# A change to a kernel

A Trainium2 kernel in Tile. Each change is traced through the code before it is run; then its result is given, and at the end why.

## The inputs

From the reference program:

~~~python
D_MODEL = 1024
BATCH = 1
SEQ = 256
DEPTH = 2
HEAD_DIM = 64
DIL_GROUPS = ((128, 1), (512, 4), (2048, 16))
HEADS_PER_DIL_GROUP = 4
N_HEADS_A = HEADS_PER_DIL_GROUP * len(DIL_GROUPS)
N_HEADS_B = 6
N_HEADS_C = 6
N_HEADS = N_HEADS_A + N_HEADS_B + N_HEADS_C
MIX_WIDTH = N_HEADS * HEAD_DIM
WIDTH_A = HEADS_PER_DIL_GROUP * HEAD_DIM
WIDTH_B = N_HEADS_B * HEAD_DIM
WIDTH_C = N_HEADS_C * HEAD_DIM
ROPE_DIM = HEAD_DIM // 4
ROPE_THETA = 500000.0
MOBA_BLOCK = 256
MOBA_TOPK = 3
MOBA_QCHUNK = 32
SB_QBLOCK = 128
D_FF = 4 * D_MODEL
N_BRANCHES = 3
NORM_EPS = 1e-6
IN_COLS = 3 * MIX_WIDTH + N_BRANCHES * D_MODEL
GRID_W = 64
CTX_LEN = 256
MIX_WIDTH_2 = D_MODEL
GROUP_WIDTH = MIX_WIDTH_2 // 2
N_Q_HEADS = GROUP_WIDTH // HEAD_DIM
N_KV_HEADS = N_Q_HEADS // 4
KV_WIDTH = N_KV_HEADS * HEAD_DIM
HYENA_WIDTH = GROUP_WIDTH
HYENA_ORDER = 2
HYENA_SHORT_CONV = 3
HYENA_EMB = 33
HYENA_HIDDEN = 64
HYENA_DECAY_TARGET = 1e-2
HYENA_SHORT_DECAY_PCT = 0.3
Q_BLOCK = 128
def setup_inputs(seed=0):
    out = dict(first_inputs(seed))
    for name, value in second_inputs(seed + 1).items():
        if name != "x":
            out[name + "_2"] = value
    return out
def setup_inputs(seed=0):
    import zlib
    import numpy as np
    out = dict(_drawn_inputs(seed))
    spreads = {}
    factors = {'glob_q_norm_2': 8.0,
     'glob_k_norm_2': 8.0,
     'hy_conv_b_2': 2.932,
     'win_q_norm_2': 8.0,
     'win_k_norm_2': 8.0,
     'win_sink_2': 8.0,
     'nat_q_norm_2': 8.0,
     'nat_k_norm_2': 8.0,
     'nat_rpb_2': 36.111}
    for name, (base, spread) in spreads.items():
        noise = np.random.default_rng([zlib.crc32(name.encode()), seed]).standard_normal(out[name].shape)
        drawn = base * np.exp(spread * noise) if base else spread * noise
        out[name] = jnp.asarray(drawn.astype(out[name].dtype))
    for name, factor in factors.items():
        out[name] = (out[name] * factor).astype(out[name].dtype)
    return out
~~~

## The kernel

This version passes the check below. Parts that the changes do not touch are left out, as marked.

~~~python
import math
from contextlib import ExitStack
import numpy as np
import concourse.bass as bass
import concourse.tile as tile
from concourse import mybir
F32 = mybir.dt.float32
F32R = mybir.dt.float32r
AF = mybir.ActivationFunctionType
ALU = mybir.AluOpType
PSUM = bass.MemoryType.PSUM
P = 128
T = 256
D = 1024
NCH = D // P
EPS = 1e-6
NEG = -1e30
def _rope1():
    inv = np.exp(np.float32(-math.log(500000.0)) * np.arange(0, 16, 2, dtype=np.float32) / np.float32(16)).astype(np.float32)
    ang = np.arange(T, dtype=np.float32)[:, None] * inv[None, :]
    cos, sin = np.cos(ang).T.astype(np.float32), np.sin(ang).T.astype(np.float32)
    c, s = np.ones((P, T), np.float32), np.zeros((P, T), np.float32)
    for h in (0, 64):
        c[h:h + 8], c[h + 8:h + 16] = cos, cos
        s[h:h + 8], s[h + 8:h + 16] = -sin, sin
    return c, s
def _consts1():
# ... lines 28 to 30 left out
    g = [causal & (q - k <= 128), causal & ((q - k) % 4 == 0), causal & ((q - k) % 16 == 0)]
    add = lambda m: np.where(m, 0.0, NEG).astype(np.float32)
    a0 = np.concatenate([add(m[:P, :P]) for m in g], 1)
    a1 = np.concatenate([add(m[P:]) for m in g], 1)
# ... lines 35 to 40 left out
    parts = {
        "ident": np.eye(P, dtype=np.float32),
        "mean": np.full((P, P), 1.0 / D, np.float32),
        "tri": tri,
# ... lines 45 to 51 left out
MAGIC = 12582912.0
SIN = [(-1.0) ** i / math.factorial(2 * i + 1) for i in range(10)]
TWO_PI = (6.28125, 0.0019353071795864769)
HYPOS = 33
SHUF8 = [i ^ 8 if i < 16 else i for i in range(32)]
QK_A = [("q", 0), ("q", 1), ("q", 2), ("q", 3), ("q", 4), ("q", 5), ("k", 0), ("k", 1), ("k", 2), ("k", 3), ("k", 4), ("k", 5)]
QK_B = [("q", 6), ("q", 7), ("k", 6), ("k", 7), ("q", 8), ("k", 8)]
QK_C = [("q", 9), ("q", 10), ("k", 9), ("k", 10), ("q", 11), ("k", 11)]
QK_ORDER = QK_A + QK_B + QK_C
GATE_ORDER = [b * 8 + 2 * i + j for i in range(4) for b in range(3) for j in range(2)]
HYPOS = 33
PERM = np.concatenate([np.arange(64) + 64 * h for p in range(4) for h in (p, p + 4)])
def _consts2():
    t = np.arange(T)
    row, col = (t // 64).astype(np.float32), (t % 64).astype(np.float32)
    inv = (np.float32(10000.0) ** (-np.arange(16, dtype=np.float32) / np.float32(16))).astype(np.float32)
    ang = np.concatenate([row[:, None] * inv, col[:, None] * inv], -1)
    cos, sin = np.cos(ang).T.astype(np.float32), np.sin(ang).T.astype(np.float32)
# ... lines 70 to 79 left out
def _hyena_consts():
    n = T
    lin = np.linspace(0.0, 1.0, n, dtype=np.float32)
    w = np.float32(2.0 * math.pi) * np.arange(n, dtype=np.float32)[:, None] / np.float32(n)
    f = np.linspace(1e-4, 15, 16, dtype=np.float32)[None, :]
    z = np.concatenate([lin[:, None], np.cos(f * w), -np.sin(f * w)], -1).astype(np.float32)
    deltas = np.linspace(math.log(1e-2) / 1.5, math.log(1e-2) / 0.3, 512, dtype=np.float32)
    decay = np.exp(-lin[:, None] * np.abs(deltas)).astype(np.float32)
    decb = decay[:P].copy()
    decb[0] = 0.0
    th = math.pi / 256
    t = np.arange(n, dtype=np.float64)[:, None]
    j = np.arange(P, dtype=np.float64)[None, :]
    ft = np.concatenate([np.cos(th * t * 2 * j), np.cos(th * t * (2 * j + 1)), np.sin(th * t * 2 * j), np.sin(th * t * (2 * j + 1))], 1)
    ft[:, 256] = 0.0
    nyq = np.stack([np.cos(math.pi * t[:, 0]), 0 * t[:, 0]], 1)
    sh = t + 0.5
    ce, co, se, so = np.cos(th * sh * 2 * j), np.cos(th * sh * (2 * j + 1)), np.sin(th * sh * 2 * j), np.sin(th * sh * (2 * j + 1))
# ... lines 98 to 100 left out
    for m in (ce, se, co, so):
# ... lines 102 to 104 left out
        g.append(m.T * wt)
    f32 = lambda v: np.ascontiguousarray(v, np.float32)
    return {"hz": f32(z.T), "dec": f32(np.concatenate([decay[:P], decay[P:], decb], 1)),
            "hft": f32(np.concatenate([ft[:P], ft[P:]], 1)), "hny": f32(np.concatenate([nyq[:P], nyq[P:]], 1)), "hfw": f32(fwd), "hgi": f32(np.concatenate(g, 1))}
_C2 = {**_consts2(), **_hyena_consts()}
SHUF1 = [i ^ 1 for i in range(32)]
def _fm_tiles(w):
    k, f = w.shape
    return w.reshape(k // P, P, f // P, P).transpose(2, 1, 0, 3).reshape(f // P, P, k)
def _tm_tiles(w, n, m=2):
    f = w.shape[1]
    return w.reshape(NCH // m, m, P, f // n, n).transpose(3, 0, 2, 1, 4).reshape(f // n, NCH // m, P, m * n)
def _layout(inputs):
    a = {k: np.asarray(v) for k, v in inputs.items()}
    out = {}
    fm = lambda x: x.T.reshape(NCH, P, -1).transpose(1, 0, 2)
    out["x"], out["ctx"] = fm(a["x"][0]), fm(a["ctx_2"][0])
    qk, vv, gt, oo, uu, dd = [], [], [], [], [], []
    for l in range(2):
        w = a["w_in"][l]
        cols = np.concatenate([np.arange(P) + (0 if t == "q" else 1536) + P * i for t, i in QK_ORDER])
        qk.append(_fm_tiles(w[:, cols]))
        vv.append(_tm_tiles(w[:, 3072:4608], 384))
# ... lines 128 to 134 left out
    out["wo"], out["wu"], out["wd"] = np.stack(oo), np.stack(uu), np.stack(dd)
    col = lambda v: v.reshape(-1, P).T
    out["g1"] = np.concatenate([col(v) for v in (a["norm_mix"][0], a["norm_mlp"][0], a["norm_mix"][1], a["norm_mlp"][1], a["norm_final"])], 1)
    out["c1"] = np.concatenate([_C1[k] for k in C1_ORDER], 1)
    w = a["w_in_2"]
    at = lambda names, sizes: dict(zip(names, np.cumsum((0,) + sizes)))
    off = at(("aq", "ak", "av", "hu", "ag", "hg"), (512, 128, 128, 1536, 512, 512))
    r = lambda t, n, p=False: off[t] + (PERM if p else np.arange(n))
    cols = np.concatenate([r("hu", 1536), r("ak", 256), r("aq", 512, True), r("ag", 512, True), r("hg", 512)])
    out["w2e"] = _fm_tiles(w[0][:, cols])
    off = at(("wq", "wk", "wv", "nq", "nk", "nv", "wg", "ng"), (512, 128, 128, 512, 512, 512, 512, 512))
    cols = np.concatenate([r("wk", 256), r("nk", 512), r("wq", 512, True), r("nq", 512), r("wg", 512, True), r("ng", 512)])
    out["w2o"] = _fm_tiles(w[1][:, cols])
    out["w2v"] = _tm_tiles(w[1][:, r("nv", 512)], T, 4)
    rows = np.concatenate([PERM, np.arange(512) + 512])
    out["wo2"] = np.stack([_fm_tiles(a["w_out_2"][l][rows]) for l in range(2)])
    ada = a["w_ada_2"].reshape(2, NCH, P, 3072)
    out["wada"] = np.stack([ada[0, :, :, :2048], ada[1, :, :, :2048], ada[:, :, :, 2048:].transpose(1, 2, 0, 3).reshape(NCH, P, 2048)])
    out["cond"] = np.stack([col(a["c_2"][0]), col(a["c_ctx_2"])], -1)
    out["bada"] = np.stack([col(a["b_ada_2"][l]) for l in range(2)], 1)
    pair = lambda v: np.concatenate([v, v])[:, None]
    hv = [col(a["norm_g_2"][0]), col(a["norm_g_2"][1])]
    hv += [pair(a[n][0]) for n in ("glob_q_norm_2", "glob_k_norm_2", "win_q_norm_2", "win_k_norm_2", "nat_q_norm_2", "nat_k_norm_2")]
    hv += [np.broadcast_to(a["win_sink_2"][0][[0, 4, 1, 5, 2, 6, 3, 7]], (P, 8))]
    cw = np.concatenate([a["hy_conv_w_2"][0], a["hy_conv_b_2"]], 0)
    hv += [cw.reshape(4, 12, P).transpose(2, 1, 0).reshape(P, 48)]
    out["g2"] = np.concatenate(hv, 1)
    hm = np.zeros((64, 131), np.float32)
    hm[:33, :64] = a["hy_w1_2"][0]
    hm[:, 64:128] = a["hy_w2_2"][0]
    hm[:, 128], hm[:, 129], hm[:, 130] = a["hy_b1_2"][0], a["hy_b2_2"][0], a["hy_freq_2"][0]
    out["hm"], out["hw3"] = hm, a["hy_w3_2"][0]
    out["skip"] = np.broadcast_to(a["hy_skip_2"][0].reshape(1, 1024), (P, 1024))
    t = np.arange(T)
    row, cl = t // 64, t % 64
    c0 = np.clip(cl - 8, 0, 48)[:, None]
    ok = (cl[None, :] >= c0) & (cl[None, :] < c0 + 16)
    ri = row[None, :] - row[:, None] + 7
    ci = np.clip(cl[None, :] - cl[:, None] + 15, 0, 30)
    bias = np.where(ok[None], a["nat_rpb_2"][0][:, ri, ci], np.float32(NEG))
    out["rpb"] = bias.reshape(8, 2, P, T).transpose(0, 2, 1, 3).reshape(8, P, 2 * T)
    out.update(_C2)
    return {k: np.ascontiguousarray(v, dtype=np.float32) for k, v in out.items()}
class _K:
    NU = {"u": 36, "v": 16}
    def __init__(self, tc, ctx, ins):
        self.tc, self.nc, self.ins = tc, tc.nc, ins
        pool = lambda n, **kw: ctx.enter_context(tc.tile_pool(name=n, bufs=1, **kw))
        self.res, self.wp, self.up, self.tp = pool("res"), pool("w"), pool("u"), pool("t")
        self.ps = pool("ps", space=PSUM)
        self.log_table, self.tanhs = None, []
    def psum(self, tag="mm"):
        return self.ps.tile([P, 512], F32, name="ps_" + tag, tag=tag, bufs={"mm": 3, "s": 2, "n": 1, "t": 1, "o": 1}[tag])
    def u(self, name, dtype=F32, tag="u"):
        return self.up.tile([P, 512], dtype, name=name, tag=tag, bufs=self.NU[tag])
    def pair(self, name, tag="u"):
        t = self.u(name, F32R, tag)
        return t[:, :T], t[:, T:]
    def t2(self, name, dtype=F32, tag="q"):
        return self.tp.tile([P, 512], dtype, name=name, tag="t2" + tag, bufs={"a": 8, "q": 4, "h": 4}[tag])
    def t1(self, name, cols=T, tag="q"):
        if cols != T:
            return self.tp.tile([P, cols], F32, name=name, tag=f"t{cols}", bufs=24)
        return self.tp.tile([P, T], F32, name=name, tag="t1" + tag, bufs={"a": 2, "q": 4}[tag])
    def tmp(self, name, cols):
        return self.t1(name) if cols == T else self.t2(name)
    def load(self, src, name="c", tag="u"):
        t = self.u(name, tag=tag)
        t = t[:src.shape[0], :src.shape[1]]
        self.nc.sync.dma_start(t, src)
        return t
    def behind(self, ins, after):
        for i in after:
            self.tc.add_manual_dep(ins.ins, i.ins.name, mybir.DependencyInfo(mybir.DependencyClass.NoSync, mybir.DependencyReason.DATA),
                                   reason="order of ScalarE's tables")
        return ins
    def table(self, after=(), name="natural_log_exp_and_others"):
        return self.behind(self.nc.scalar.preload_act_table_set(name), after)
    def split(self, hi, lo, v):
        self.nc.scalar.copy(hi, v)
        self.nc.vector.tensor_sub(lo, v, hi)
    def raw(self, src, n=1024):
        t = self.wp.tile([P, 1024], F32, name="raw", tag="raw", bufs=5)
        self.nc.sync.dma_start(t[:, :n], src)
        return t[:, :n]
    def weights(self, src, n=1024):
        raw = self.raw(src, n)
        hi = self.wp.tile([P, 1024], F32R, name="hi", tag="hi", bufs=3)
        lo = self.wp.tile([P, 1024], F32R, name="lo", tag="lo", bufs=3)
        self.split(hi[:, :n], lo[:, :n], raw)
        return hi, lo
    def mm3(self, out, w, x, start, stop):
        mm = self.nc.tensor.matmul
        (wh, wl), (xh, xl) = w, x
        mm(out, wh, xh, start=start, stop=False)
        mm(out, wh, xl, start=False, stop=False)
        mm(out, wl, xh, start=False, stop=stop)
    def fm(self, out, w, at, acts, start=True, stop=True):
        hi, lo = w
        n = len(acts)
        for c in range(n):
            s = slice((at + c) * P, (at + c + 1) * P)
            self.mm3(out, (hi[:, s], lo[:, s]), acts[c], start and c == 0, stop and c == n - 1)
    def tm(self, srcs, n, h, emit):
        acc = [self.psum() for _ in range(2)]
        for c2, src in enumerate(srcs):
            hi, lo = self.weights(src, 2 * n)
            for t, p in enumerate(acc):
                s = slice(t * P, (t + 1) * P)
                for c in (2 * c2, 2 * c2 + 1):
                    cs = slice((c % 2) * n, (c % 2 + 1) * n)
                    xh, xl = h[c]
                    self.mm3(p[:, :n], (xh[:, s], xl[:, s]), (hi[:, cs], lo[:, cs]), c == 0, c == NCH - 1)
        for t, p in enumerate(acc):
            emit(t, p[:, :n])
    def rsqrt(self, r, v, t):
        nc = self.nc
        nc.vector.tensor_scalar(t, v, EPS, None, op0=ALU.add)
        self.last_ln = nc.scalar.activation(r, t, AF.Ln)
        if self.log_table:
            self.behind(self.last_ln, [self.log_table])
        nc.scalar.activation(r, r, AF.Exp, scale=-0.5)
        nc.vector.tensor_mul(t, t, r)
        nc.vector.scalar_tensor_tensor(t, t, -0.5, r, op0=ALU.mult, op1=ALU.mult)
        nc.vector.scalar_tensor_tensor(r, t, 1.5, r, op0=ALU.add, op1=ALU.mult)
    def acc(self):
        return _Squares(self)
    def rstd(self, acc):
        p = self.psum("n")
        acc.mean(p[:, :T])
        r = self.tp.tile([P, T], F32, name="rstd", tag="rstd", bufs=3)
        self.rsqrt(r, p[:, :T], self.t1("nt"))
        return r
    def sigmoids(self, pairs):
        nc = self.nc
        with self.tc.issue_after(self.last_exp.ins):
            done = [nc.scalar.activation(out, x, AF.Sigmoid) for out, x in pairs]
        self.table(done)
    def exp(self, *args, **kw):
        self.last_exp = self.nc.scalar.activation(*args, **kw)
    def exp_rows(self, sb, mn, scale, src=None):
        ls = self.t1("ls", 1)
        self.exp(sb, sb if src is None else src, AF.Exp, scale=scale, bias=mn, accum_out=ls)
        return ls
class _Squares:
    def __init__(self, k):
        self.k, self.sum = k, k.tp.tile([P, T], F32, name="acc", tag="acc", bufs=2)
    def add(self, c, x, g=1.0):
        nc = self.k.nc
        if c == 0:
            nc.scalar.activation(self.sum, x, AF.Square, scale=g)
            return
        sq = self.k.tp.tile([P, T], F32, name="sq", tag="sq", bufs=2)
        nc.scalar.activation(sq, x, AF.Square, scale=g)
        if c == NCH - 1:
            self.last = sq
        else:
            nc.gpsimd.tensor_add(self.sum, self.sum, sq)
    def mean(self, p):
        for i, a in enumerate((self.sum, self.last)):
            self.k.nc.tensor.matmul(p, self.k.mean, a, start=i == 0, stop=i == 1)
    def mean_tok(self, p, t):
        for i, a in enumerate((self.sum, self.last)):
            self.k.nc.tensor.matmul(p, a[:, t * P:(t + 1) * P], self.k.mean[:, :2], start=i == 0, stop=i == 1)
def _bc(ap, n):
    return ap[:, None, :].to_broadcast([P, n, ap.shape[-1]])
def _v3(t):
    return t.rearrange("p (a b) -> p a b", b=T)
def _half(half):
    return slice(half * 64, half * 64 + 64)
def block1(k, x, first, layers=(0, 1), fill=None):
    nc, ins = k.nc, k.ins
    g1 = k.g1
    def gx(c, gi):
        g = g1[:, gi * 8 + c:gi * 8 + c + 1]
        hi, lo = k.pair("h")
        nc.scalar.activation(hi, x[c], AF.Copy, scale=g)
        nc.vector.scalar_tensor_tensor(lo, x[c], g, hi, op0=ALU.mult, op1=ALU.subtract)
        return hi, lo
    h = [gx(c, 2 * layers[0]) for c in range(NCH)]
    acc = None
    for l in layers:
# ... lines 317 to 323 left out
        def rstd_tok():
            p = k.psum("n")
            for t in range(2):
                acc.mean_tok(p[:, 2 * t:2 * t + 2], t)
            r = k.t1("rtok", 4)
            k.rsqrt(r, p[:, :4], k.t1("ntok", 4))
            return r
        def qk_block(b, rope):
            nonlocal rstd, rtok, acc
            p = k.psum()
            for f in range(2):
                k.fm(p[:, f * T:(f + 1) * T], first.pop() if first else k.weights(ins["wqk"][l, 2 * b + f]), 0, h)
            if acc is None:
                acc = k.acc()
# ... lines 338 to 342 left out
            if rope:
                qs, sh = k.t2("qs"), k.t2("sh")
                nc.vector.tensor_tensor(_v3(qs), _v3(p), _bc(rstd, 2), op=ALU.mult)
                nc.vector.stream_shuffle(sh, qs, SHUF8)
                nc.vector.tensor_tensor(_v3(sh), _v3(sh), _bc(ropes, 2), op=ALU.mult)
                nc.vector.tensor_tensor(_v3(qs), _v3(qs), _bc(ropec, 2), op=ALU.mult)
                nc.vector.tensor_add(out, qs, sh)
            else:
                nc.vector.tensor_tensor(_v3(out), _v3(p), _bc(rstd, 2), op=ALU.mult)
            for f in range(2):
                qkt[QK_ORDER[2 * b + f]] = out[:, f * T:(f + 1) * T]
        def v_group(n):
            def emit(t, p):
                v = k.u("v")[:, :384]
                nc.scalar.activation(v, p, AF.Copy, scale=rtok[:, 2 * t:2 * t + 1])
                vt[n, t] = v
            k.tm([ins["wv"][l, n, i] for i in range(4)], 384, h, emit)
        def pv(o, heads, pT, start, stop):
            for t in range(2):
                for half in range(2):
                    n, off = divmod(heads[half], 6)
                    out, p = (o[_half(half), P * t:T], pT[half][:, T * t:T * t + T - P * t])
                    nc.tensor.matmul(out, vt[n, t][:, off * 64:off * 64 + 64], p, start=start and t == 0, stop=stop and t == 1)
        def softmax_pair(o, hs, masks):
            ng = len(hs[0])
            prob = []
            for qt in range(2):
                nk = (qt + 1) * P
                sbs = [[k.t2("sb", tag="a")] + ([k.t1("sb", tag="a")] if ng * nk > 512 else []) for _ in range(2)]
                prev = [1e30, 1e30]
                per = 512 // nk
                for i, g in enumerate(range(0, ng, per)):
                    n = min(ng - g, per)
                    sp = [k.psum("s") for _ in range(2)]
                    for j in range(n):
                        for half in range(2):
                            hd, ps = hs[half][g + j], _half(half)
                            nc.tensor.matmul(sp[half][:, j * nk:(j + 1) * nk], qkt["q", hd // 2][ps, qt * P:(qt + 1) * P],
                                             qkt["k", hd // 2][ps, :nk], start=True, stop=True)
                    mask = masks[1][i] if qt else masks[0]
                    for half in range(2):
                        mn = k.t1("mn", 1)
# ... lines 385 to 387 left out
                for half in range(2):
# ... lines 389 to 393 left out
                    for s in sb:
                        nc.vector.tensor_scalar(s, s, ls[0], None, op0=ALU.mult)
                    prob.append(sb)
            for g in range(ng):
                pT = []
                for half in range(2):
# ... lines 400 to 403 left out
                    nc.tensor.transpose(tp[:, T:T + P], p1[g // 2][:, g % 2 * T + P:(g % 2 + 1) * T], k.ident)
                    pT.append(k.t2("pT", tag="a"))
                    nc.scalar.copy(pT[half][:, :384], tp[:, :384])
                pv(o, [hs[half][g] for half in range(2)], pT, g == 0, g == ng - 1)
        def stick_pair(o, hds):
# ... lines 409 to 414 left out
            for half in range(2):
                z, e, a = (k.t2(n, tag="a")[:, :384] for n in ("z", "e", "a"))
                nc.vector.scalar_tensor_tensor(z, sps[half][:, :384], 0.125, maskc, op0=ALU.mult, op1=ALU.add)
                nc.scalar.activation(e, z, AF.Abs)
                nc.scalar.activation(e, e, AF.Exp, scale=-1.0)
                nc.scalar.activation(e, e, AF.Ln, bias=1.0)
                nc.vector.scalar_tensor_tensor(e, z, 0.0, e, op0=ALU.max, op1=ALU.add)
                lp = k.psum("s")
# ... lines 423 to 429 left out
        def head_pair(fn, *args):
            o = k.psum("o")
            fn(o, *args)
            hi, lo = k.pair("oT", "v")
            k.split(hi, lo, o[:, :T])
            oT.append((hi, lo))
# ... lines 436 to 452 left out
        for b in range(12):
# ... lines 454 to 456 left out
            gt = k.u("gt")
            nc.vector.tensor_tensor(_v3(gt), _v3(p), _bc(rstd, 2), op=ALU.mult)
            gates[b % 3, b // 3] = gt
        k.sigmoids([(g, g) for _, g in sorted(gates.items(), key=lambda i: i[0][::-1])] + (fill(l, 0) if fill else []))
        mg = []
        for b in range(4):
            ws = [k.weights(ins["wo"][l, 2 * b + f]) for f in range(2)]
            m = k.t2("m")
            for i, (c0, n) in enumerate(((0, 2), (2, 3), (5, 3))):
                p = k.psum(("mm", "s", "mm")[i])
                for f in range(2):
                    k.fm(p[:, f * T:(f + 1) * T], ws[f], c0, oT[c0:c0 + n])
                t = k.t2("mt") if i else m
                nc.vector.tensor_mul(t, p, gates[i, b])
                if i:
                    nc.gpsimd.tensor_add(m, m, t)
            for f in range(2):
                hi, lo = k.pair("mg")
                k.split(hi, lo, m[:, f * T:(f + 1) * T])
                mg.append((hi, lo))
        h = []
        acc = k.acc()
        for c in range(NCH):
            p = k.psum()
            k.fm(p[:, :T], k.weights(ins["wo"][l, 8 + c]), 0, mg)
            nc.vector.tensor_add(x[c], p[:, :T], x[c])
            h.append(gx(c, 2 * l + 1))
            acc.add(c, x[c])
        rs2 = None
        for hf in range(2):
            u = []
            for b in range(8 * hf, 8 * hf + 8):
                p = k.psum()
                for f in range(2):
                    k.fm(p[:, f * T:(f + 1) * T], k.weights(ins["wu"][l, 2 * b + f]), 0, h)
                if rs2 is None:
                    rs2 = k.rstd(acc)
                    nc.vector.tensor_mul(rs2, rs2, rs2)
                    acc = k.acc()
                if fill:
                    fill(l, 1)
                r, uh, ul = k.t2("r"), k.u("uh", F32R, "vu"[hf]), k.u("ul", F32R, "vu"[hf])
                nc.scalar.activation(r, p, AF.Relu)
                nc.vector.tensor_mul(r, r, r)
                k.split(uh, ul, r)
                for f in range(2):
                    s = slice(f * T, (f + 1) * T)
                    u.append((uh[:, s], ul[:, s]))
            if hf:
                h = []
                if l == layers[-1]:
                    acc2 = k.acc()
            for c in range(NCH):
                p = k.psum()
                for q in range(2):
                    k.fm(p[:, :T], k.weights(ins["wd"][l, 2 * hf + q, c]), 0, u[8 * q:8 * q + 8], q == 0, q == 1)
                t = k.t1("dn")
                nc.vector.tensor_mul(t, p[:, :T], rs2)
                nc.vector.tensor_add(x[c], x[c], t)
                if fill:
                    fill(l, 1)
                if hf:
                    if l != layers[-1]:
                        h.append(gx(c, 2 * l + 2))
                    acc.add(c, x[c])
                    if l == layers[-1]:
                        acc2.add(c, x[c], g1[:, 32 + c:33 + c])
    if fill:
        fill(1, 3)
    rf = k.rstd(acc)
    rr = None
    if fill:
        gg = k.res.tile([P, NCH], F32, name="gg")
        nc.vector.tensor_mul(gg, g1[:, 32:40], k.ada[:, 0, 8:16, 0])
        p, v = k.psum("n"), k.t1("nv")
        acc2.mean(p[:, :T])
        nc.vector.tensor_mul(v, p[:, :T], rf)
        nc.vector.tensor_mul(v, v, rf)
        rr = k.tp.tile([P, T], F32, name="rstd", tag="rstd", bufs=3)
        k.rsqrt(rr, v, k.t1("nt"))
        nc.vector.tensor_mul(rr, rr, rf)
        hx = modulate(k, x, lambda c: gg[:, c:c + 1], lambda c: k.ada[:, 0, c, 0:1], rr)
    def finish():
        for c in range(NCH):
            nc.vector.scalar_tensor_tensor(x[c], x[c], g1[:, 32 + c:33 + c], rf, op0=ALU.mult, op1=ALU.mult)
    if fill:
        return hx, finish
    finish()
def ada(k):
    nc, ins, g2 = k.nc, k.ins, k.g2
    sc = k.res.tile([P, NCH, 2], F32, name="sc")
    e = k.res.tile([P, NCH, 2], F32, name="sce")
    b = k.res.tile([P, 2, 24], F32, name="bada")
    out = k.res.tile([P, 2, 24, 2], F32, name="adaT")
    nc.sync.dma_start(sc, ins["cond"])
    nc.sync.dma_start(b, ins["bada"])
    yield [(e, sc)]
    nc.vector.tensor_mul(sc, sc, e)
    groups = [[(l, s) for s in range(4)] for l in range(2)] + [[(l, s) for l in range(2) for s in (4, 5)]]
    for i, group in enumerate(groups):
        ps = k.psum("o")
        for c in range(NCH):
            raws = [k.raw(ins["wada"][i, c, :, 1024 * n:1024 * n + 1024]) for n in range(2)]
            for g in range(4):
                nc.tensor.matmul(ps[32 * g:32 * g + 2, :], sc[:, c, :], raws[g // 2][:, 512 * (g % 2):512 * (g % 2) + 512],
                                 start=c == 0, stop=c == NCH - 1)
            if c < NCH - 1:
                yield
        rows = k.t2("rows")
        nc.gpsimd.memset(rows, 0.0)
        tp = k.psum("o")
        for g in range(4):
            r = slice(32 * g, 32 * g + 2)
            nc.scalar.copy(rows[r, :], ps[r, :])
        for j in range(4):
            nc.tensor.transpose(tp[:, j * P:(j + 1) * P], rows[:, j * P:(j + 1) * P], k.ident)
        tv = tp.rearrange("p (a b) -> p a b", b=P)
        for g, (l, s) in enumerate(group):
            nc.vector.tensor_tensor(out[:, l, 4 * s:4 * s + 4, :], tv[:, :, 32 * g:32 * g + 2],
                                    b[:, l, 4 * s:4 * s + 4, None].to_broadcast([P, 4, 2]), op=ALU.add)
        yield
    for l in range(2):
        v = out[:, l, 8:16, :]
        nc.vector.tensor_scalar(v, v, 1.0, None, op0=ALU.add)
        nc.vector.tensor_tensor(v, v, g2[:, 8 * l:8 * l + 8, None].to_broadcast([P, 8, 2]), op=ALU.mult)
    k.ada = out
def hyena_spectra(k, spec):
# ... lines 584 to 587 left out
    for i in range(2):
        ps = k.psum("s")
        nc.tensor.matmul(ps[:64, :T], hm[:HYPOS, :64] if i == 0 else hm[:, 64:128], h, start=True, stop=True)
        a = k.u("ha")[:64, :T]
        n = k.t1("hn")[:64]
        nc.vector.tensor_scalar(a, ps[:64, :T], hm[:, 128 + i:129 + i], hm[:, 130:131], op0=ALU.add, op1=ALU.mult)
        nc.vector.tensor_scalar(n, a, 1.0 / (2 * math.pi), MAGIC, op0=ALU.mult, op1=ALU.add)
        nc.vector.tensor_scalar(n, n, MAGIC, None, op0=ALU.subtract)
        for part in TWO_PI:
            nc.vector.scalar_tensor_tensor(a, n, -part, a, op0=ALU.mult, op1=ALU.add)
        t, p = k.t1("ht")[:64], k.u("hp")[:64, :T]
        nc.vector.tensor_mul(t, a, a)
        nc.vector.tensor_scalar(p, t, SIN[-1], SIN[-2], op0=ALU.mult, op1=ALU.add)
        for cf in SIN[-3::-1]:
            nc.vector.tensor_mul(p, p, t)
# ... lines 603 to 612 left out
    ny = k.res.tile([P, 4], F32, name="ny")
    nyr = k.res.tile([P, 4], F32R, name="nyr")
# ... lines 615 to 618 left out
    for o in range(2):
        w3 = [k.load(ins["hw3"][:, 512 * (2 * o + d):512 * (2 * o + d) + 512], "w3") for d in range(2)]
        skip = k.load(ins["skip"][:, 512 * o:512 * o + 512], "skip")
        f = {}
        sq = k.t2("fsq", tag="h")
        for t in range(2):
            for d in range(2):
                ps = k.psum("s")
                nc.tensor.matmul(ps, h[:, t * P:(t + 1) * P], w3[d], start=True, stop=True)
                f[d, t] = k.u("f")
                nc.vector.tensor_mul(f[d, t], ps, dec[2 if (d, t) == (1, 0) else t])
                if (d, t) == (0, 0):
                    nc.scalar.activation(sq, f[d, t], AF.Square)
                else:
                    s2 = k.t2("fs2", tag="h")
                    nc.scalar.activation(s2, f[d, t], AF.Square)
                    nc.gpsimd.tensor_add(sq, sq, s2)
                yield
        ps = k.psum("s")
        nc.tensor.matmul(ps, k.ones, sq, start=True, stop=True)
        r = k.u("fr")
        k.rsqrt(r, ps, k.t2("fn", tag="h"))
        yield
        for i, op in enumerate((ALU.add, ALU.subtract)):
            eo = []
            for t in range(2):
                v = k.t2("fv", tag="h")
                hi, lo = k.u("fh", F32R), k.u("fl", F32R)
                nc.vector.tensor_tensor(v, f[0, t], f[1, t], op=op)
# ... lines 648 to 650 left out
            for m in range(2):
                ps = k.psum("s")
                for t in range(2):
                    s = slice(P * (2 * i + m), P * (2 * i + m) + P)
                    k.mm3(ps, (ft[t][0][:, s], ft[t][1][:, s]), eo[t], t == 0, t == 1)
                sp = k.t2("sp", tag="h")
                nc.vector.tensor_mul(sp, ps, r)
                if i == 0:
                    nc.gpsimd.tensor_add(sp, sp, skip)
                nc.sync.dma_start(spec[o][:, 2 * i + m, :], sp)
                if i + m == 0:
                    ny = k.t2("Ny", tag="h")
                    nc.gpsimd.tensor_copy(ny, sp)
                    ps = k.psum("s")
                    for t in range(2):
# ... lines 666 to 671 left out
def context(k):
    nc, ins = k.nc, k.ins
    cx = []
    for c in range(0, NCH, 2):
        t = k.u("cx")
        nc.sync.dma_start(_v3(t), ins["ctx"][:, c:c + 2])
        cx += [t[:, :T], t[:, T:]]
    return cx
def modulate(k, xs, scale, shift, r):
    nc = k.nc
    h = []
    for c in range(NCH):
        t = k.t1("mt")
        nc.vector.scalar_tensor_tensor(t, xs[c], scale(c), r, op0=ALU.mult, op1=ALU.mult)
        hi, lo = k.pair("h")
        nc.scalar.activation(hi, t, AF.Identity, bias=shift(c))
        nc.vector.scalar_tensor_tensor(lo, t, shift(c), hi, op0=ALU.add, op1=ALU.subtract)
        h.append((hi, lo))
    return h
def modnorm(k, xs, l, j):
    acc = k.acc()
    for c in range(NCH):
        acc.add(c, xs[c])
    adc = lambda which: lambda c: k.ada[:, l, 8 * which + c, j:j + 1]
    return modulate(k, xs, adc(1), adc(0), k.rstd(acc))
def block2(k, x, spec):
    nc, ins, g2 = k.nc, k.ins, k.g2
    adc = lambda l, which, c, j: k.ada[:, l, 8 * which + c, j:j + 1]
    gcol = {n: 16 + i for i, n in enumerate(("gq", "gk", "wq", "wk", "nq", "nk"))}
    sink, cwo = 22, 30
    g8 = k.res.tile([P, 22], F32, name="g8")
    nc.vector.tensor_scalar(g8, g2[:, :22], 0.125, None, op0=ALU.mult)
    nsink = k.res.tile([P, 8], F32, name="nsink")
    nc.vector.tensor_scalar(nsink, g2[:, sink:sink + 8], -1.0, None, op0=ALU.mult)
    rope2 = k.load(ins["rope2"], "rope2")
    rc, rs = rope2[:, :T], rope2[:, T:]
    def proj(src, b, hs):
        ws = [k.weights(src[2 * b + f]) for f in range(2)]
        out = []
        for h in hs:
            p = k.psum()
            for f in range(2):
                k.fm(p[:, f * T:(f + 1) * T], ws[f], 0, h)
            out.append(p)
        return out
    def qknorm(p, n, g, rope, eighth, out):
# ... lines 718 to 722 left out
        k.rsqrt(r, mp[:, :n], k.tmp("qn", n))
        gc = (g8 if eighth else g2)[:, gcol[g]:gcol[g] + 1]
        if not rope:
            nc.vector.scalar_tensor_tensor(out, p, gc, r, op0=ALU.mult, op1=ALU.mult)
            return
        sh = k.tmp("qsh", n)
        nc.vector.scalar_tensor_tensor(r, p, gc, r, op0=ALU.mult, op1=ALU.mult)
        nc.vector.stream_shuffle(sh, r, SHUF1)
        nc.vector.tensor_tensor(_v3(sh), _v3(sh), _bc(rs, n // T), op=ALU.mult)
        nc.vector.tensor_tensor(_v3(r), _v3(r), _bc(rc, n // T), op=ALU.mult)
        nc.vector.tensor_add(out, r, sh)
    def silu2(p, tanh):
        out = k.u("sg")
        k.tanhs.append(k.behind(nc.scalar.activation(out, p, AF.Tanh, scale=0.5), [tanh]))
        nc.vector.scalar_tensor_tensor(out, out, 1.0, p, op0=ALU.add, op1=ALU.mult)
        return [out[:, :T], out[:, T:]]
    def values(p):
        vf, out = k.t1("vf"), k.u("vt")
        nc.scalar.copy(vf, p)
        tp = k.psum("n")
        for t in range(2):
            nc.tensor.transpose(tp[:, t * P:(t + 1) * P], vf[:, t * P:(t + 1) * P], k.ident)
        nc.scalar.copy(out[:, :T], tp[:, :T])
        return [out[:, :P], out[:, P:T]]
# ... lines 747 to 789 left out
    def attend_pairs(fn, out, start=0, stop=2):
        for i in range(start, stop):
            os_ = k.u("os", tag="v")
            for f in range(2):
                o = k.psum("o")
                fn(o, 2 * i + f)
                nc.scalar.copy(os_[:, f * T:(f + 1) * T], o[:, :T])
                out.append(os_[:, f * T:(f + 1) * T])
    def gated(o, sg, out):
        y = k.t1("y")
        nc.vector.scalar_tensor_tensor(y, sg, 0.5, o, op0=ALU.mult, op1=ALU.mult)
        hi, lo = k.pair("y")
        k.split(hi, lo, y)
        out.append((hi, lo))
    def project_out(l, y, j, xx, at=0):
        n = len(y)
        for c in range(NCH):
            p = k.psum()
            k.fm(p[:, :T], k.weights(ins["wo2"][l, c, :, at * P:(at + n) * P], n * P), 0, y)
            nc.vector.scalar_tensor_tensor(xx[c], p[:, :T], adc(l, 2, c, j), xx[c], op0=ALU.mult, op1=ALU.add)
    def tables():
        fw, gi = (k.u("fwh", F32R), k.u("fwl", F32R)), [(k.u("gih", F32R), k.u("gil", F32R)) for _ in range(2)]
        k.split(*fw, k.raw(ins["hfw"], 512))
        raw = k.raw(ins["hgi"])
        for i in range(2):
            k.split(*gi[i], raw[:, 512 * i:512 * i + 512])
        return fw, gi
# ... lines 817 to 820 left out
    for s in range(2):
# ... lines 822 to 824 left out
        for b in range(2):
# ... lines 826 to 828 left out
            qs[s] += [q[:, :T], q[:, T:]]
        keys = [kt if s else kt[:, :T]]
        vh = [[v[:, _half(half)] for v in vs[:4 if s else 2]] for half in range(2)]
        attend_pairs(lambda o, pr: attend(o, qs[s][pr], keys, vh), os_[s])
    parts = {}
    def hyena_in(b):
        for s, p in enumerate(proj(ins["w2e"], b, hs)):
            dst = k.u("part")
            parts[s, b // 2, b % 2] = dst
            for f in range(2):
                ch = 2 * b + f
                w = lambda i: g2[:, cwo + 4 * ch + i:cwo + 4 * ch + i + 1]
                a, q = dst[:, f * T:(f + 1) * T], p[:, f * T:(f + 1) * T]
                nc.scalar.activation(a, q, AF.Identity, scale=w(1), bias=w(3))
                nc.vector.scalar_tensor_tensor(a[:, 1:], q[:, :T - 1], w(0), a[:, 1:], op0=ALU.mult, op1=ALU.add)
                nc.vector.scalar_tensor_tensor(a[:, :T - 1], q[:, 1:], w(2), a[:, :T - 1], op0=ALU.mult, op1=ALU.add)
    def hyena_conv(s, o):
        Ae, Ao, Be, Bo, Ny = sp[o]
        sides = []
        for op in (ALU.add, ALU.subtract):
            e = k.t2("he", tag="h")
            for i in range(2):
                z = _v3(parts[s, o, i])
# ... lines 852 to 858 left out
        Y = []
        for cols, ms in ((((0, 0), (1, 2)), (Ae, Be, Ny)), (((1, 3), (0, 1)), (Ao, Bo, Ao))):
# ... lines 861 to 866 left out
            for m0, m1, op in ((ms[0], ms[1], ALU.subtract), (ms[1], ms[2], ALU.add)):
                t0, t1 = k.t2("h0", tag="h"), k.t2("h1", tag="h")
                nc.vector.tensor_mul(t0, zp[0], m0)
                nc.vector.tensor_mul(t1, zp[1], m1)
                nc.gpsimd.tensor_tensor(t0, t0, t1, op=op)
                yh, yl = k.u("Yh", F32R, "v"), k.u("Yl", F32R, "v")
                k.split(yh, yl, t0)
# ... lines 874 to 883 left out
    if finish:
        finish()
    tanh = k.table([k.last_ln], "exp_and_others")
    for b in range(4):
        hyena_in(b)
# ... lines 889 to 898 left out
    for b in range(4):
        for s, p in enumerate(proj(ins["w2e"], 9 + b, hs)):
            for f, g in enumerate(silu2(p, tanh)):
                gated(os_[s][2 * b + f] if b < 2 else parts[s, 2, b - 2][:, f * T:(f + 1) * T], g, ys[s])
    k.log_table = k.table(k.tanhs)
    cx = context(k)
# ... lines 905 to 908 left out
    band = k.load(ins["band"], "band")
    kw, vw = k.u("kw"), [None, None]
    q, sg, os_, kn, vn = {}, [], [], {}, {}
    def queries(b, g, eighth):
        p, = proj(ins["w2o"], b, [hx])
        t = k.u("q")
        qknorm(p, 512, g, eighth, True, t)
        for f in range(2):
            q[2 * (b - 3) + f] = t[:, f * T:(f + 1) * T]
    for b in range(2):
        queries(3 + b, "wq", True)
    for s, p in enumerate(proj(ins["w2o"], 0, hs)):
        qknorm(p[:, :T], T, "wk", s == 1, False, kw[:, (1 - s) * T:(2 - s) * T])
        vw[1 - s] = values(p[:, T:])
    vw = vw[0] + vw[1]
    vh = [[v[:, _half(half)] for v in vw] for half in range(2)]
    attend_pairs(lambda o, pr: attend(o, q[pr], [kw[:, :T], kw[:, T:]], vh, [band, band], 2 * pr), os_)
    def neighbours(o, pr):
        bias = [k.load(ins["rpb"][2 * pr + half], "rpb", "v") for half in range(2)]
        b = pr // 2
        f = slice((pr % 2) * T, (pr % 2 + 1) * T)
        at = [(2 * pr + half) % 4 * 64 for half in range(2)]
        attend(o, q[4 + pr], [kn[b, s][:, f] for s in (1, 0)],
               [[vn[b, s][:, t * T + a:t * T + a + 64] for s in (1, 0) for t in range(2)] for a in at], bias)
    for b in range(2):
        for s, p in enumerate(proj(ins["w2o"], 1 + b, hs)):
# ... lines 935 to 938 left out
        for s in range(2):
            p = k.psum()
            for t in range(2):
                for c in range(NCH):
                    hi, lo = ws[c // 4]
                    cs = slice((c % 4) * T, (c % 4 + 1) * T)
                    xh, xl = hs[s][c]
                    ts = slice(t * P, (t + 1) * P)
                    k.mm3(p[:, t * T:(t + 1) * T], (xh[:, ts], xl[:, ts]), (hi[:, cs], lo[:, cs]), c == 0, c == NCH - 1)
            vn[b, s] = k.u("vn")
            nc.scalar.copy(vn[b, s], p)
        if b == 0:
            attend_pairs(neighbours, os_, 0, 1)
    tanh = k.table([k.last_ln], "exp_and_others")
    attend_pairs(neighbours, os_, 1, 2)
    for b in range(4):
        p, = proj(ins["w2o"], 7 + b, [hx])
        sg += silu2(p, tanh)
    for at in (0, 4):
        y = []
        for c in range(at, at + 4):
            gated(os_[c], sg[c], y)
        project_out(1, y, 0, x, at)
def _program(tc, ins, out, stop=7):
    nc = tc.nc
    with ExitStack() as ctx:
        k = _K(tc, ctx, ins)
        k.table()
        k.g1 = k.res.tile([P, 40], F32, name="g1")
        first = [k.weights(ins["wqk"][0, 0])]
        nc.scalar.dma_start(k.g1, ins["g1"])
        x = [k.res.tile([P, T], F32, name=f"x{c}") for c in range(NCH)]
        for c in range(NCH):
            (nc.scalar if c % 2 else nc.sync).dma_start(x[c], ins["x"][:, c])
        im = k.res.tile([P, 2 * P], F32, name="im")
        nc.scalar.dma_start(im, ins["c1"][:, :2 * P])
        k.ident, k.mean = im[:, :P], im[:, P:]
        k.neg1 = k.res.tile([P, P], F32, name="neg1")
        nc.gpsimd.memset(k.neg1, -1.0)
        bo = k.res.tile([P, 2 * P], F32, name="bo")
        k.g2 = k.res.tile([P, 78], F32, name="g2")
        k.blk, k.ones = bo[:, :P], bo[:, P:]
        dp = ctx.enter_context(tc.tile_pool(name="dp", bufs=1, space=bass.MemoryType.DRAM))
        spec = [dp.tile([P, 5, 512], F32, name=f"spec{o}") for o in range(2)]
        steps, more = ada(k), hyena_spectra(k, spec)
        calls = 0
        def rest():
            yield from steps
            k.hc = modnorm(k, context(k), 0, 1)
            yield from more
        def fill(l, at):
            nonlocal calls
            if at == 0:
                if l == 0:
                    nc.sync.dma_start(bo, ins["blk"])
                    nc.sync.dma_start(k.g2, ins["g2"])
                return next(steps) if l == 0 else []
            if at == 1:
                calls += 1
                if l == 1:
                    next(left, None)
                else:
                    for _ in range(2):
                        next(more, None)
                    if calls % 2:
                        next(steps, None)
            if (l, at) == (1, 3):
                for _ in left:
                    pass
                next(b2)
        left, b2 = rest(), block2(k, x, spec)
        hx = None
        if stop & 3:
            hx = block1(k, x, first, [l for l in range(2) if stop >> l & 1], fill if stop & 4 else None)
        if stop & 4:
            if not stop & 2:
                k.last_exp = nc.scalar.activation(k.neg1[:, :1], k.neg1[:, :1], AF.Copy)
                k.sigmoids(fill(0, 0))
                fill(1, 3)
            for _ in range(1):
                try:
                    b2.send(hx)
                except StopIteration:
                    pass
        for c in range(NCH):
            nc.scalar.dma_start(out[:, c], x[c])
def kernel(**inputs):
    import concourse.bacc as bacc
    from concourse.bass_utils import run_bass_kernel_spmd
    arrays = _layout(inputs)
    nc = bacc.Bacc("TRN2", target_bir_lowering=False, num_devices=1)
    ins = {n: nc.dram_tensor(n, a.shape, mybir.dt.from_np(a.dtype), kind="ExternalInput").ap() for n, a in arrays.items()}
    out = nc.dram_tensor("out_0_dram", (P, NCH, T), F32, kind="ExternalOutput").ap()
    with tile.TileContext(nc) as tc:
        _program(tc, ins, out)
    r = run_bass_kernel_spmd(nc, [arrays], core_ids=[0])
    got = np.asarray(r.results[0]["out_0_dram"])
    return np.ascontiguousarray(got.transpose(2, 1, 0)).reshape(1, T, D)
~~~

## The check

Each version is built for the chip and then run in the instruction-level simulator with its race detector on. The run must end, and the outputs must be finite and agree with the reference within bounds. A version can fail by a data race, a semaphore race, a deadlock, NaN or inf, wrong values, a read of memory that it has not written, or a refusal by the build. The simulator fills memory that was never written with NaN and refuses most reads of bytes that still belong to an earlier tile. Tile gives a tile its slot at its first write; tiles of one tag take their slots in the order in which the code first writes them, while other ready work may be reordered; a deadlock over slots is found when the kernel is built.

## Change 1, to the kernel above

~~~diff
--- before.py
+++ after.py
@@ -179,14 +179,14 @@
     NU = {"u": 36, "v": 16}
     def __init__(self, tc, ctx, ins):
         self.tc, self.nc, self.ins = tc, tc.nc, ins
-        pool = lambda n, **kw: ctx.enter_context(tc.tile_pool(name=n, bufs=1, **kw))
+        pool = lambda n, **kw: ctx.enter_context(tc.tile_pool(name=n, **({} if n == "u" else dict(bufs=1)), **kw))
         self.res, self.wp, self.up, self.tp = pool("res"), pool("w"), pool("u"), pool("t")
         self.ps = pool("ps", space=PSUM)
         self.log_table, self.tanhs = None, []
     def psum(self, tag="mm"):
         return self.ps.tile([P, 512], F32, name="ps_" + tag, tag=tag, bufs={"mm": 3, "s": 2, "n": 1, "t": 1, "o": 1}[tag])
     def u(self, name, dtype=F32, tag="u"):
-        return self.up.tile([P, 512], dtype, name=name, tag=tag, bufs=self.NU[tag])
+        return self.up.tile([P, 512], dtype, name=name, tag=name)
     def pair(self, name, tag="u"):
         t = self.u(name, F32R, tag)
         return t[:, :T], t[:, T:]
@@ -249,12 +249,11 @@
             emit(t, p[:, :n])
     def rsqrt(self, r, v, t):
         nc = self.nc
-        nc.vector.tensor_scalar(t, v, EPS, None, op0=ALU.add)
-        self.last_ln = nc.scalar.activation(r, t, AF.Ln)
+        self.last_ln = nc.scalar.activation(r, v, AF.Ln, bias=self.eps[:v.shape[0]])
         if self.log_table:
             self.behind(self.last_ln, [self.log_table])
         nc.scalar.activation(r, r, AF.Exp, scale=-0.5)
-        nc.vector.tensor_mul(t, t, r)
+        nc.vector.scalar_tensor_tensor(t, v, EPS, r, op0=ALU.add, op1=ALU.mult)
         nc.vector.scalar_tensor_tensor(t, t, -0.5, r, op0=ALU.mult, op1=ALU.mult)
         nc.vector.scalar_tensor_tensor(r, t, 1.5, r, op0=ALU.add, op1=ALU.mult)
     def acc(self):
@@ -495,7 +494,7 @@
                     acc = k.acc()
                 if fill:
                     fill(l, 1)
-                r, uh, ul = k.t2("r"), k.u("uh", F32R, "vu"[hf]), k.u("ul", F32R, "vu"[hf])
+                r, uh, ul = k.t2("r"), k.u("uh", F32R, "v"), k.u("ul", F32R, "v")
                 nc.scalar.activation(r, p, AF.Relu)
                 nc.vector.tensor_mul(r, r, r)
                 k.split(uh, ul, r)
@@ -538,7 +537,7 @@
         hx = modulate(k, x, lambda c: gg[:, c:c + 1], lambda c: k.ada[:, 0, c, 0:1], rr)
     def finish():
         for c in range(NCH):
-            nc.vector.scalar_tensor_tensor(x[c], x[c], g1[:, 32 + c:33 + c], rf, op0=ALU.mult, op1=ALU.mult)
+            nc.gpsimd.scalar_tensor_tensor(x[c], x[c], g1[:, 32 + c:33 + c], rf, op0=ALU.mult, op1=ALU.mult)
     if fill:
         return hx, finish
     finish()
@@ -975,6 +974,8 @@
         k.ident, k.mean = im[:, :P], im[:, P:]
         k.neg1 = k.res.tile([P, P], F32, name="neg1")
         nc.gpsimd.memset(k.neg1, -1.0)
+        k.eps = k.res.tile([P, 1], F32, name="eps")
+        nc.gpsimd.memset(k.eps, EPS)
         bo = k.res.tile([P, 2 * P], F32, name="bo")
         k.g2 = k.res.tile([P, 78], F32, name="g2")
         k.blk, k.ones = bo[:, :P], bo[:, P:]
@@ -995,13 +996,10 @@
                 return next(steps) if l == 0 else []
             if at == 1:
                 calls += 1
-                if l == 1:
-                    next(left, None)
-                else:
-                    for _ in range(2):
-                        next(more, None)
-                    if calls % 2:
-                        next(steps, None)
+                if l == 0:
+                    next(more, None)
+                if calls % 2:
+                    next(left if l else steps, None)
             if (l, at) == (1, 3):
                 for _ in left:
                     pass
~~~

### Trace

1. The hunks, in order.
- Pool lambda: every pool except "u" still gets `bufs=1`. "u" now gets no `bufs` argument.
- `u()`: `tag=tag, bufs=self.NU[tag]` becomes `tag=name` with no `bufs`. The shared tags "u" (36 slots) and "v" (16 slots) disappear, and each name ("h", "oT", "gt", "uh", ...) is its own tag. Each tile is 512 fp32, 2 KiB per partition.
- `rsqrt`: the add of EPS into `t` goes. Ln takes a bias operand `self.eps`, and one `scalar_tensor_tensor` reads `v` again.
- `uh`/`ul`: the tag argument is "v" in both halves.
- `finish`: `nc.vector` becomes `nc.gpsimd` over x, g1 and rf.
- `_program`: new `k.eps` [128, 1] in `res`, filled by a memset.
- `fill`: one `more` step per call in layer 0 instead of two. `left` advances on every second call in layer 1 instead of on every call.

2. `rsqrt`. Is the bias written before it is read? `nc.gpsimd.memset(k.eps, EPS)` stands in `_program` before `block1` is called, and `self.eps` is the same attribute. Tile tracks the write and the read and puts a semaphore between GpSimd and ScalarE. `self.eps[:v.shape[0]]` with v of 128 partitions is [128, 1], one scalar per partition. The Trainium skill gives ACTIVATE as func(scale*in + bias) with a per-partition bias pointer, so Ln(v + EPS) is formed as before.

3. The second read of `v`. `nc.vector.scalar_tensor_tensor(t, v, EPS, r, op0=ALU.add, op1=ALU.mult)` has v in PSUM and r in SBUF for the callers `rstd`, `rstd_tok` and the hyena norm. That is one PSUM tensor input, which VectorE may take. In the `rr` call v is the SBUF tile `k.t1("nv")` and t is `k.t1("nt")`. Both carry tag t1q, which has 4 slots, so the two are live together without trouble. The printed callers pass a t distinct from v. The value is (v + EPS) * r, the same as the old t * r. The call in `qknorm` passes `mp[:, :n]` and `k.tmp("qn", n)`; the allocation of its r is left out. The arithmetic closes for the printed callers.

4. `finish` on GpSimd. x[c], the g1 column and rf are all SBUF tiles, and the output is x[c] in place. GpSimd touches no PSUM here. rf comes from tag "rstd" and is held until its last reader, which Tile counts. `finish` is called in `block2` before `hyena_in`, as it was; only the engine differs. No printed line makes an operand illegal.

5. `fill` counts. One layer makes 16 calls from the wu loop (2 halves of 8) and 16 from the wd loop (2 halves of 8), 32 in all. In layer 0, `calls` is 1..32 and the odd values give 16 steps of `ada`, the same number as before. Each group yields 7 times inside its c loop and once at its end, so 16 steps finish exactly two groups and no `ps = k.psum("o")` stays open when layer 1's `head_pair` asks for the one "o" bank. In layer 1 the 16 steps on odd calls run the third group in 8, and then `hc` and whatever is left of `more`. Whatever remains is drained by `for _ in left` at (1, 3), before `next(b2)`. At the printed yields of `hyena_spectra` the PSUM result has already been read, so no "s" bank has an outstanding reader there. The remaining yields of `hyena_spectra` are partly left out and are not guessed at. The order of effects is preserved in what is printed.

6. `uh`/`ul` tag. `u()` now ignores its `tag` argument, so "v" against "u" makes no difference. All that counts is tag "uh" and tag "ul". In each half, `u.append(...)` keeps 8 tiles of `uh` and 8 of `ul` alive until the wd loop reads `u[0:8]` and `u[8:16]` for every c.

7. The pool. How many slots does tag "h" have, and how many are needed? `h = [gx(c, 2 * layers[0]) for c in range(NCH)]` calls `k.pair("h")` eight times. Each pair is one tile, with hi in the first half and lo in the second. So there are 8 tiles of tag "h", first written in the order c = 0..7 by `nc.scalar.activation(hi, ...)`.
- Readers: `k.fm(p..., h)` in `qk_block` reads acts[0] to acts[7] into one accumulation. The later blocks, `v_group` and the gate blocks read all eight again.
- Tile 0 is released only after its last reader. That reader lies behind the first block's matmul on acts[7] in TensorE's program order.

8. Running it with one slot: c = 0 takes the slot. c = 1 waits for the release of tile 0, which needs the last matmul on h[0]. That matmul comes after the first block's matmul on h[1], which needs the write of c = 1. The cycle closes at the second tile. With two slots it closes at c = 2; with seven, at c = 7. Only 8 or more slots get past this place. The old tag "u" gave 36, and the diff puts no number in its place.

9. Would some larger default rescue it? `gt = k.u("gt")` makes 12 tiles (b = 0..11), all kept in `gates` until `k.sigmoids` and then until the wo products. So any uniform count must be at least 12. Names in the pool include h, oT, mg, v, gt, uh, ul, cx, ha, hp, w3, skip, f, fr, fh, fl, rope2, sg, vt, os, y, part, fwh, fwl, gih, gil, Yh, Yl, band, kw, q, vn and rpb, 33 at least. 33 tags * 12 slots * 2 KiB = 792 KiB per partition, against about 208 KiB usable. A fixed count per tag therefore either closes the cycle or does not fit. Only a pool that sizes itself to the live tiles when `bufs` is absent would serve, and nothing printed gives that meaning.

10. Is a reordering able to avoid the cycle? Tiles of one tag are first written in code order, and reads by an accumulation over all eight h tiles cannot finish with fewer than eight present. `gt` is listed alike: the readers `nc.vector.tensor_mul(t, p, gates[i, b])` come in the code after all twelve writes, and the ScalarE sigmoids are listed after the loop. Priority in the heap does not help.

11. Weighing. The rsqrt rewrite, the GpSimd `finish`, the eps tile and the fill schedule close on their printed lines. The "u" pool does not. Its tag "h" needs 8 live slots and "gt" has 12 tiles, while the slot count has been dropped to the pool's default. With a small default the first stall is among the first eight `gx` tiles, found when the kernel is built as a deadlock over slots. A default large enough for 12 would be a lack of space instead, and a missing default an argument error; both are less likely. The forecast is a deadlock over the "h" slots, with some doubt left over what an absent `bufs` means.

Verdict before the run: it deadlocks (chance of passing: 17 in 100).

### Result

The version was refused by the build.

~~~text
AssertionError: Pool "u" was declared without bufs=, so tiles allocated from it must pass bufs= explicitly
  line 313, in block1: h = [gx(c, 2 * layers[0]) for c in range(NCH)]
  line 309, in gx: hi, lo = k.pair("h")
  line 191, in pair: t = self.u(name, F32R, tag)
  line 189, in u: return self.up.tile([P, 512], dtype, name=name, tag=name)
~~~

## Trying a fix

The message says that pool "u" has no `bufs=` default, so every tile must pass its own count. The pool lambda dropped the default and `u()` dropped `bufs=self.NU[tag]`; the first `k.pair("h")` in `gx` is refused. A repair has to supply counts that fit. One tag per name does not: in code order h keeps 16 (`hc` and `hx` together), gt 12, mg 8, uh 8, ul 8, oT 6 and v 4, already 62 slots or 124 KiB. Pool "w" takes 44 KiB and pool "t" at least 45 KiB, 213 KiB in all against about 208 KiB usable, before the other names. The `tag=name` line is therefore itself the fault. Restoring the shared tags with 36 and 16 slots supplies the counts, while the pool without a default and every other hunk stay.

~~~diff
--- before.py
+++ after.py
@@ -187,5 +187,5 @@
         return self.ps.tile([P, 512], F32, name="ps_" + tag, tag=tag, bufs={"mm": 3, "s": 2, "n": 1, "t": 1, "o": 1}[tag])
     def u(self, name, dtype=F32, tag="u"):
-        return self.up.tile([P, 512], dtype, name=name, tag=name)
+        return self.up.tile([P, 512], dtype, name=name, tag=tag, bufs=self.NU[tag])
     def pair(self, name, tag="u"):
         t = self.u(name, F32R, tag)
~~~

Every "u" tile now carries a count, and the pool is back at 52 slots, 104 KiB. The "v" tag holds 16 `uh`/`ul` tiles in each half; the second half waits for the first half's `wd` readers, which precede it. The risks are that `more`, now advanced 32 steps in layer 0, may hold "u" slots through layer 1's attention, and that the build may refuse `scalar_tensor_tensor` on GpSimd. Neither shows in printed lines, so passing is likelier than not. Chance of passing: 71 in 100.

The patched version was refused by the build.

~~~text
ValueError: I-12341: Engine Pool is invalid for TensorScalarPtr instruction. Must be DVE. A scalar_tensor_tensor runs only on the Vector engine (DVE), and the compiler refuses the program. Use nc.vector.scalar_tensor_tensor
  line 1031, in kernel: _program(tc, ins, out)
  line 1018, in _program: b2.send(hx)
  line 884, in block2: finish()
  line 540, in finish: nc.gpsimd.scalar_tensor_tensor(x[c], x[c], g1[:, 32 + c:33 + c], rf, op0=ALU.mult, op1=ALU.mult)
~~~

### A second try, on top of the first

The run shows that the first fault is gone: all "u" tiles are placed up to `finish`, and a second fault that it hid now shows. The message says that a `scalar_tensor_tensor` runs only on the Vector engine, and that Pool is invalid for it. The change's `finish` line issues `nc.gpsimd.scalar_tensor_tensor` with the g1 column as pointer scalar, and `block2` calls it at line 884. It is the only such call printed. A repair has to supply the product x * g1 * rf in a form that Pool takes. Going back to `nc.vector` would do, but gives up the move to GpSimd. Two `nc.gpsimd.tensor_tensor` multiplies keep it: first by the column broadcast over T, then by rf, in the old order of products. Other printed GpSimd calls already use `tensor_tensor`.

~~~diff
--- before.py
+++ after.py
@@ -538,5 +538,6 @@
     def finish():
         for c in range(NCH):
-            nc.gpsimd.scalar_tensor_tensor(x[c], x[c], g1[:, 32 + c:33 + c], rf, op0=ALU.mult, op1=ALU.mult)
+            nc.gpsimd.tensor_tensor(x[c], x[c], g1[:, 32 + c:33 + c].to_broadcast([P, T]), op=ALU.mult)
+            nc.gpsimd.tensor_tensor(x[c], x[c], rf, op=ALU.mult)
     if fill:
         return hx, finish
~~~

No pointer scalar is left on Pool, all operands are fp32 in SBUF, and no space is added. Tile orders the second in-place multiply after the first on each x[c]. New is a [128, 1] column broadcast along the free dimension as a GpSimd input, which no printed line shows on that engine. The build had not yet scheduled the slots, so a deadlock over slots could still appear; passing remains likelier. Chance of passing: 73 in 100.

The patched version passed the check.

The run bears out both patches, which cure the faults for the check; no chip ran the patched version. It gives up the tag per name and splits one instruction into two. Three readings are corrected. "itself the fault": the message reports the missing count, and `tag=name` only stands in the way of a repair for lack of space, by a count that no run tested. "oT 6": the slices `oT[c0:c0+n]` reach 8, so 64 slots. "placed": only the tile requests had been accepted.

## Why change 1 failed

Two rules decide the case. A pool declared without `bufs=` gives its tiles no count, so each tile request must bring one; this is the message's rule. Before the change each tile of "u" passed `bufs=self.NU[tag]`, and that alone was enough: the first patch restores only this argument with its tag, the pool stays without a default, and the slots come out.

The second rule is the build's too: `scalar_tensor_tensor` belongs to the Vector engine, where `finish` issued it before the change. The first refusal came at the first `gx`, long before `finish` was traced, and hid it. Here a plain `tensor_tensor` multiply is accepted on GpSimd, also with the g1 column broadcast over T.

With a pool default of `bufs=1`, `tag=name` kept and `finish` repaired, step 8's slot cycle on "h" would likely follow (not run).

On a chip. The build refuses this version, so no program exists and nothing reaches a chip.

The trace in hindsight. Steps 8 and 9 rest on the assumption that an absent `bufs` still yields some slot count. Step 11 named "a missing default an argument error" and set it aside as less likely, without evidence. The verdict "it deadlocks" followed from that and was false, because the build stopped before any slots were given out. The printed code showed that no count was given anywhere for pool "u", which left a refusal at least as open as a deadlock; that the builder has no default is stated by the message alone.

Step 9's floor of 12 for a uniform count is too low: `hc` and `hx` are live together, which takes 16 tiles of "h". Its way out, a pool sized to the live tiles, would not serve either with a tag per name: by the corrected count of the first try, 64 slots take 128 KiB beside at least 89 KiB of "w" and "t", more than the usable 208 KiB (not run).

Step 6 is right that the `tag` argument became inert here, but under the repaired `u()` the "v" of `uh`/`ul` matters again: 8 + 8 tiles fill exactly 16 slots, and the patched version passed.

Step 4 checked the operands of `finish` and that no PSUM is touched, but not whether the engine takes the instruction. The second message shows that it does not, so step 11's claim that the GpSimd `finish` closes was false. The `rsqrt`, eps and `fill` hunks passed together in the patched version; no run tested one alone.

To carry over. When a change removes a slot count from a pool, check that each tile drawn from it still gets `bufs` from the pool or from its own call, before analysing slot lifetimes: the build refuses a tile with neither. When a change moves an instruction to another engine, check that the engine takes that instruction, not only that it can reach the operands.
